# A change to a kernel

A Trainium2 kernel in Tile. Each change is traced through the code before it is run; then its result is given, and at the end why.

## The reference

~~~python
import numpy as np
def setup_inputs():
    batch, heads, seq, dim = 8, 12, 512, 64
    depth = int(np.log2(seq))
    return {
        "Q": np.random.randn(batch, heads, seq, dim).astype(np.float32),
        "K": np.random.randn(batch, heads, seq, dim).astype(np.float32),
        "V": np.random.randn(batch, heads, seq, dim).astype(np.float32),
    }
def reference(Q: np.ndarray, K: np.ndarray, V: np.ndarray) -> np.ndarray:
    batch, heads, seq, dim = Q.shape
    scale = 1.0 / np.sqrt(dim)
    mask = np.zeros((seq, seq))
    for i in range(seq):
        mask[i, i] = 1
        parent = i
        while parent > 0:
            parent = (parent - 1) // 2
            mask[i, parent] = 1
    scores = np.einsum('bhqd,bhkd->bhqk', Q, K) * scale
    scores = scores + (1 - mask) * (-1e9)
    weights = np.exp(scores - np.max(scores, axis=-1, keepdims=True))
    weights = weights / (np.sum(weights, axis=-1, keepdims=True) + 1e-10)
    return np.einsum('bhqk,bhkd->bhqd', weights, V).astype(np.float32)
import numpy as _np_drawn
_drawn = setup_inputs
def setup_inputs():
    _np_drawn.random.seed(105976188)
    return _drawn()
~~~

## The kernel

This version passes the check below.

~~~python
from contextlib import ExitStack
import numpy as np
import ml_dtypes
import concourse.bass as bass
import concourse.tile as tile
from concourse import bass_utils, mybir
from concourse._compat import with_exitstack
CODE = 2048.0
CODE_ROWS = 40
NOUT = 22
BEHIND = 48
UNITS = (
    ("A", 0), ("B", 0), ("L", 3), ("L", 1), ("A", 3), ("B", 3),
    ("T", 0), ("T", 3), ("T", 2), ("T", 1),
    ("A", 2), ("B", 2), ("L", 0), ("L", 2), ("A", 1), ("B", 1),
)
ROWS = {"T": 0, "L": 32, "A": 64, "B": 96}
TOP = 6
TILE2 = (0, 12, 10, 2)
SELF = (2, 3, 2, 3)
ORDER = (2, 0, 3, 1)
PLACE = (1, 3, 0, 2)
def _psum_unit(u):
    return 9 * (u % 2) + u // 2
def _slot_layout(t):
    found = sorted((_psum_unit(u), ROWS[kind]) for u, (kind, s) in enumerate(UNITS) if s == t)
    return [r for _, r in found], [u for u, _ in found]
def _nodes(u0):
    return np.concatenate(
        [4 * (ROWS[kind] + np.arange(32)) + t for kind, t in UNITS[u0:u0 + 4]]
    )
def _path(n):
    return [1.0 if c == "1" else -1.0 for c in bin(n + 1)[3:]]
def _mask_codes():
    k1 = np.zeros((64, 128), np.float32)
    q1 = np.zeros((64, 4, 128), np.float32)
    k2 = np.zeros((64, 128), np.float32)
    q2 = np.zeros((64, 4, 128), np.float32)
    def key(codes, row, bits, col, node):
        path = _path(node)
        assert len(path) <= bits
        codes[row:row + len(path), col] = np.array(path) * CODE
        codes[row + bits, col] = -len(path) * CODE
    def query(codes, row, bits, col, node):
        path = _path(node)[:bits]
        codes[(slice(row, row + len(path)),) + col] = path
        codes[(row + bits,) + col] = 1.0
    for c, node in enumerate(_nodes(TOP)):
        key(k1, 0, 7, c, node)
    for t in range(4):
        for c, node in enumerate(_nodes(TILE2[t])):
            key(k2, 10 * t, 9, c, node)
        for p in range(128):
            node = 4 * p + t
            query(q1, 0, 7, (PLACE[t], p), node)
            if p >= 32:
                query(q2, 10 * (SELF[t] if p < 64 else t), 9, (PLACE[t], p), node)
    return np.concatenate([k1, q1.reshape(64, -1), k2, q2.reshape(64, -1)], axis=1)
def _permutations():
    eye = np.eye(128, dtype=np.float32)
    out = [eye[:, r:r + 32] for r in (0, 64, 32, 96)]
    for t in range(4):
        out += [eye[:, r:r + 32] for r in _slot_layout(t)[0]]
    return np.concatenate(out, axis=1)
@with_exitstack
def kernel_body(
    ctx: ExitStack,
    tc: tile.TileContext,
    Q: bass.AP,
    K: bass.AP,
    V: bass.AP,
    out: bass.AP,
):
    nc = tc.nc
    B, H, S, D = Q.shape
    P = nc.NUM_PARTITIONS
    assert S == 512 and D == 64 and P == 128 and (B * H) % 4 == 0
    scale = float(1.0 / np.sqrt(D))
    NH = B * H
    NQ = NH // 4
    NP = 2 * NQ
    KB, VB = 8, 16
    assert NH % VB == 0
    fp32 = mybir.dt.float32
    bf16 = mybir.dt.bfloat16
    AF = mybir.ActivationFunctionType
    ALU = mybir.AluOpType
    Qr = Q.rearrange("b h (p t) d -> p (b h) (t d)", t=4)
    Kr = K.rearrange("b h (p t) d -> p (b h) (t d)", t=4)
    Vr = V.rearrange("b h (p t) d -> p (b h) (t d)", t=4)
    Or = out.rearrange("b h (p t) d -> p (b h) (t d)", t=4)
    perm_dram = nc.inline_tensor(_permutations().astype(ml_dtypes.bfloat16), name="tree_perms")
    code_dram = nc.inline_tensor(
        _mask_codes()[0:CODE_ROWS].astype(ml_dtypes.bfloat16), name="tree_codes"
    )
    ctx.enter_context(tc.manual_schedule())
    consts = ctx.enter_context(tc.tile_pool(name="consts", bufs=1))
    loads = ctx.enter_context(tc.tile_pool(name="loads", bufs=4))
    vloads = ctx.enter_context(tc.tile_pool(name="vloads", bufs=3))
    work = ctx.enter_context(tc.tile_pool(name="work", bufs=4))
    etpool = ctx.enter_context(tc.tile_pool(name="etpool", bufs=3))
    small = ctx.enter_context(tc.tile_pool(name="small", bufs=4))
    opool = ctx.enter_context(tc.tile_pool(name="opool", bufs=NOUT))
    psS = ctx.enter_context(tc.tile_pool(name="psS", bufs=1, space=bass.MemoryType.PSUM))
    psT = ctx.enter_context(tc.tile_pool(name="psT", bufs=1, space=bass.MemoryType.PSUM))
    psO = ctx.enter_context(tc.tile_pool(name="psO", bufs=1, space=bass.MemoryType.PSUM))
    ptile = consts.tile([P, 640], bf16)
    codes = consts.tile([P, 1280], bf16)
    first = {}
    for name, src in (("K", Kr), ("Q", Qr)):
        first[name] = consts.tile([P, 2, 4, D], fp32, name=f"first{name}")
    def first_load(eng, name, src):
        eng.dma_start(
            out=first[name][:, :, :, :].rearrange("p h t d -> p h (t d)"), in_=src[:, 0:2, :]
        )
    first_load(nc.sync, "K", Kr)
    nc.scalar.dma_start(out=ptile[:, :], in_=perm_dram.ap())
    first_load(nc.scalar, "Q", Qr)
    nc.sync.dma_start(out=codes[0:CODE_ROWS, :], in_=code_dram.ap())
    nc.sync.dma_start(out=codes[64:64 + CODE_ROWS, :], in_=code_dram.ap())
    qperm = ptile[:, 0:128]
    perms = [ptile[:, 128 + 128 * t:256 + 128 * t] for t in range(4)]
    k1code = codes[:, 0:128]
    q1code = codes[:, 128:640]
    k2code = codes[:, 640:768]
    q2code = codes[:, 768:1280]
    warm = small.tile([P, 1], fp32, name="warm")
    nc.vector.memset(warm[:, :], 0.0)
    nc.scalar.activation(out=warm[:, :], in_=warm[:, :], func=AF.Exp, scale=scale)
    NV = 2
    NE = 3
    vts, e2s = [], []
    for n in range(NE):
        e2_n = consts.tile([P, 2, 4, 128], bf16, name=f"e2_{n}")
        nc.vector.memset(e2_n[:, :, :, 0:32], 0.0)
        e2s.append(e2_n)
    for n in range(NV):
        vt_n = consts.tile([P, VB, 5, D + 2], bf16, name=f"vt{n}")
        nc.vector.memset(vt_n[:, :, :, D:D + 1], 1.0)
        vts.append(vt_n)
    qsts, ksts, vsts = {}, {}, {}
    qTs, kTs, kqps, obs, ets, ofs = {}, {}, {}, {}, {}, {}
    def load(kept, pool, name, size, src, h0, n):
        b = h0 // size
        if b not in kept:
            kept[b] = pool.tile([P, size, 4, D], bf16, name=name)
        nc.gpsimd.dma_start(
            out=kept[b][:, h0 % size:h0 % size + n, :, :].rearrange("p h t d -> p h (t d)"),
            in_=src[:, h0:h0 + n, :],
        )
    def load_qk(h0, n):
        load(ksts, loads, "kst", KB, Kr, h0, n)
        load(qsts, loads, "qst", KB, Qr, h0, n)
    def load_v(h0, n):
        load(vsts, vloads, "vst", VB, Vr, h0, n)
    def spread_top(o, h0=0, h1=VB):
        for j in range(4):
            nc.gpsimd.tensor_copy(
                out=vts[o % NV][32 * j:32 * j + 32, h0:h1, 0, 0:D],
                in_=vsts[o][0:32, h0:h1, UNITS[TOP + j][1], :],
            )
    def spread_leaves(o, r, h0, h1):
        p = 64 if r else 0
        nc.vector.tensor_copy(
            out=vts[o % NV][p:p + 64, h0:h1, 1 + r:4 + r:2, 0:D],
            in_=vsts[o][64:128, h0:h1, r:3 + r:2, :],
        )
    def spread_l7(o, quad, h0, h1):
        first, slot, step = ((2, 0, 3), (2, 2, -1), (1, 3, -3), (1, 1, 1))[quad]
        src = vsts[o][32:64, h0:h1, slot, :]
        src = bass.AP(
            src.tensor, src.offset, [list(src.ap[0]), list(src.ap[1]), [step * D, 2], [1, D]]
        )
        nc.vector.tensor_copy(
            out=vts[o % NV][32 * quad:32 * quad + 32, h0:h1, first:first + 3:2, 0:D], in_=src
        )
    def transpose_one(dst, i, a, t, units, st, perm):
        step = units[1] - units[0]
        if units[2] - units[1] == step:
            dst = dst[64 * a:64 * a + 64, units[0]:units[3] + 1:step, :]
        else:
            gap = units[2] - units[0]
            dst = dst[64 * a:64 * a + 64, units[0]:units[0] + 2 * gap, :].rearrange(
                "p (x y) c -> p x y c", x=2
            )[:, :, 0:2, :]
        nc.tensor.transpose(
            out=dst, in_=st[2 * i // KB][:, 2 * i % KB + a, t, :], identity=perm
        )
    def transpose(i):
        kqp = psT.tile([P, 2, 32, 32], bf16, name="kqp")
        kqps[i] = kqp
        for t in range(4):
            for a in range(2):
                transpose_one(kqp[:, 0, :, :], i, a, t, _slot_layout(t)[1], ksts, perms[t])
        for x, t in enumerate(ORDER):
            for a in range(2):
                transpose_one(
                    kqp[:, 1, :, :], i, a, t, [2 * x, 2 * x + 1, 2 * x + 9, 2 * x + 10],
                    qsts, qperm,
                )
    def evac(i):
        kq = work.tile([P, 2, 16, 32], bf16, name="kq")
        kTs[i] = kq[:, 0, :, :]
        qTs[i] = kq[:, 1, :, :].rearrange("p (t u) c -> p t (u c)", t=4)
        src = kqps[i][:, :, 0:18, :]
        src = bass.AP(
            src.tensor, src.offset,
            [list(src.ap[0]), [1024, 2], [32, 8], [9 * 32, 2], [1, 32]],
        )
        nc.vector.tensor_copy(
            out=kq[:, :, :, :].rearrange("p k (x y) c -> p k x y c", y=2), in_=src
        )
    def keys(i, a, u):
        return kTs[i][64 * a:64 * a + 64, u:u + 4, :].rearrange("p u c -> p (u c)")
    def scores1(i):
        sp = psS.tile([P, 2, 512], fp32, name="s1")
        for a in range(2):
            nc.tensor.matmul(
                out=sp[:, a, :], lhsT=k1code[64 * a:64 * a + CODE_ROWS, :],
                rhs=q1code[64 * a:64 * a + CODE_ROWS, :], start=True, stop=False,
            )
        for a in range(2):
            nc.tensor.matmul(
                out=sp[:, a, :], lhsT=keys(i, a, TOP),
                rhs=qTs[i][64 * a:64 * a + 64, :, :].rearrange("p t c -> p (t c)"),
                start=False, stop=True,
            )
        et = etpool.tile([P, 2, 4, 128], bf16, name="e1")
        nc.scalar.activation(
            out=et[:, :, :, :].rearrange("p a t c -> p (a t c)"),
            in_=sp[:, :, :].rearrange("p a c -> p (a c)"),
            func=AF.Exp, scale=scale,
        )
        ets[i] = et
    def scores2(i):
        sp = psS.tile([P, 2, 4, 128], fp32, name="s2")
        flat = sp[:, :, :, :].rearrange("p a t c -> p a (t c)")
        for a in range(2):
            nc.tensor.matmul(
                out=flat[:, a, 32:512], lhsT=k2code[64 * a:64 * a + CODE_ROWS, :],
                rhs=q2code[64 * a:64 * a + CODE_ROWS, 32:512], start=True, stop=False,
            )
        for t, lo, hi in ((2, 32, 192), (0, 192, 256), (3, 288, 448), (1, 448, 512)):
            for a in range(2):
                nc.tensor.matmul(
                    out=flat[:, a, lo:hi], lhsT=keys(i, a, TILE2[t]),
                    rhs=qTs[i][64 * a:64 * a + 64, :, :].rearrange("p t c -> p (t c)")[:, lo:hi],
                    start=False, stop=t == 1,
                )
        nc.scalar.activation(
            out=e2s[i % NE][:, :, :, 32:128].rearrange("p a t c -> p (a t) c"),
            in_=sp[:, :, :, 32:128].rearrange("p a t c -> p (a t) c"),
            func=AF.Exp, scale=scale,
        )
    def values(i):
        obs[i] = ob = psO.tile([P, 2, 512], fp32, name="ob")
        e1, e2, vt = ets[i], e2s[i % NE], vts[(2 * i // VB) % NV]
        def product(e, a, t, tile_v, lo=0, hi=128, **flags):
            nc.tensor.matmul(
                out=ob[lo:hi, a, 65 * t:65 * t + 65],
                lhsT=e[:, a, PLACE[t], lo:hi],
                rhs=vt[:, 2 * i % VB + a, tile_v, 0:D + 1],
                **flags,
            )
        for a in range(2):
            for t in range(4):
                product(e1, a, t, 0, start=t == 0, stop=False)
            for t in (2, 3):
                product(e2, a, t, 1 + t, start=False, stop=False)
        for a in range(2):
            for t in (0, 1):
                product(e2, a, t, 1 + SELF[t], 0, 64, start=False, stop=t == 1)
                product(e2, a, t, 1 + t, 64, 128, start=False, stop=t == 1)
    def norm(i):
        q, r = divmod(i, 2)
        if r == 0:
            ofs[q] = opool.tile([P, 4, 4, D], fp32, name="of")
        o4 = obs[i][:, :, 0:260].rearrange("p a (t c) -> p a t c", c=D + 1)
        rec = small.tile([P, 2, 4, 1], fp32, name="rec")
        nc.vector.reciprocal(out=rec[:, :, :, :], in_=o4[:, :, :, D:D + 1])
        nc.vector.tensor_tensor(
            out=ofs[q][:, 2 * r:2 * r + 2, :, :],
            in0=o4[:, :, :, 0:D],
            in1=rec[:, :, :, :].to_broadcast([P, 2, 4, D]),
            op=ALU.mult,
        )
    def store(eng, q, h0=0, n=4):
        eng.dma_start(
            out=Or[:, 4 * q + h0:4 * q + h0 + n, :],
            in_=ofs[q][:, h0:h0 + n, :, :].rearrange("p h t d -> p h (t d)"),
        )
    def pool_program():
        ops = [(load_qk, 2, 2), (load_v, 0, 4), (load_qk, 4, 4), (load_v, 4, 4)]
        ops += [(load_qk, 8, 4), (spread_top, 0, 0, 4), (load_v, 8, 8), (load_qk, 12, 4)]
        ops += [(spread_top, 0, 4, 8), (load_v, 16, 8), (load_qk, 16, 8), (spread_top, 0, 8, 16)]
        ops += [(load_v, 24, 8), (load_qk, 24, 8), (spread_top, 1, 0, 8)]
        ops += [(load_v, 32, 8), (load_v, 40, 8), (spread_top, 1, 8, 16), (load_qk, 32, 8)]
        stored = 0
        for h in range(40, NH, KB):
            ops.append((load_qk, h, KB))
            if h % VB == KB:
                if h + KB + VB <= NH:
                    ops += [(load_v, h + KB, KB), (load_v, h + VB, KB)]
                ops.append((spread_top, h // VB))
            while 4 * stored + 4 + BEHIND <= h + KB:
                ops.append((store, nc.gpsimd, stored))
                stored += 1
        ops += [(store, nc.gpsimd, q) for q in range(stored, NQ - 1)]
        return ops
    def ready(op, i):
        f, args = op[0], op[1:]
        if f is load_qk:
            return 2 * (i + 3) >= args[0] + args[1] - 4 * KB
        if f is load_v:
            return 2 * i >= args[0] + args[1] - 3 * VB
        if f is spread_top:
            return 2 * i >= VB * (args[0] + 1 - NV)
        return 2 * i >= 4 * (args[1] + 1)
    def spread_vector(i):
        todo = []
        if i == 0:
            todo = [(0, k, 0, 4) for k in range(6)]
        elif i == 1:
            todo = [(0, k, 4, 8) for k in range(6)]
        elif i in (2, 3):
            todo = [(0, k, 8, 16) for k in range(3 * i - 6, 3 * i - 3)]
        elif i < 12:
            todo = [(1, k, 8 * (i // 8), 8 * (i // 8) + 8) for k in ((0,), (1, 2), (3,), (4, 5))[i % 4]]
        elif i < 16:
            todo = [(2, k, 0, VB) for k in ((0,), (1, 2), (3,), (4, 5))[i % 4]]
        else:
            o, k = divmod(i + 6, 8)
            if 2 <= o < NH // VB and k < 6:
                todo = [(o, k, 0, VB)]
        for o, part, h0, h1 in todo:
            if part < 4:
                spread_l7(o, part, h0, h1)
            else:
                spread_leaves(o, part - 4, h0, h1)
    program = pool_program()
    def pool(i):
        while program and ready(program[0], i):
            op = program.pop(0)
            op[0](*op[1:])
    idle = consts.tile([P, 512], bf16)
    nc.vector.memset(idle[:, :], 0.0)
    spin = psS.tile([P, 2, 512], fp32, name="s1")
    for _ in range(7):
        nc.tensor.matmul(
            out=spin[:, 0, :], lhsT=idle[:, 0:128], rhs=idle[:, :], start=True, stop=True
        )
    for kept, name, src in ((ksts, "kst", "K"), (qsts, "qst", "Q")):
        kept[0] = loads.tile([P, KB, 4, D], bf16, name=name)
        nc.vector.tensor_copy(out=kept[0][:, 0:2, :, :], in_=first[src][:, :, :, :])
    pool(-1)
    transpose(0)
    evac(0)
    for i in range(NP + 1):
        if i < NP:
            scores1(i)
            scores2(i)
        if i >= 1:
            values(i - 1)
            norm(i - 1)
        for n in ([i + 1] if i < 2 else [3, 4] if i == 2 else [i + 2]):
            if n < NP:
                transpose(n)
                evac(n)
        spread_vector(i)
        pool(i)
        if i == NP - 1:
            store(nc.sync, NQ - 1, 0, 2)
    assert not program
    store(nc.sync, NQ - 1, 2, 1)
    store(nc.scalar, NQ - 1, 3, 1)
_INS = ['Q', 'K', 'V']
_OUTS = [((8, 12, 512, 64), 'float32')]
def kernel(**inputs):
    import numpy as _np
    import concourse.bacc as _bacc
    import concourse.tile as _tile
    from concourse import mybir as _mybir
    from concourse.bass_utils import run_bass_kernel_spmd as _run
    nc = _bacc.Bacc("TRN2", target_bir_lowering=False, num_devices=1)
    arrays, args = {}, []
    for name in _INS:
        a = _np.ascontiguousarray(inputs[name])
        if a.dtype.kind in "iu":
            a = a.astype(_np.int64)
        arrays[f"in_{name}_dram"] = a
        args.append(nc.dram_tensor(f"in_{name}_dram", a.shape, _mybir.dt.from_np(a.dtype), kind="ExternalInput").ap())
    for i, (shape, dtype) in enumerate(_OUTS):
        dt = _mybir.dt.from_np(_np.dtype(dtype))
        args.append(nc.dram_tensor(f"out_{i}_dram", shape, dt, kind="ExternalOutput").ap())
    with _tile.TileContext(nc) as tc:
        kernel_body(tc, *args)
    r = _run(nc, [arrays], core_ids=[0])
    got = tuple(r.results[0][f"out_{i}_dram"] for i in range(len(_OUTS)))
    return got[0]
~~~

## The check

Each version is built for the chip and then run in the instruction-level simulator with its race detector on. The run must end, and the outputs must be finite and agree with the reference within bounds. A version can fail by a data race, a semaphore race, a deadlock, NaN or inf, wrong values, a read of memory that it has not written, or a refusal by the build. The simulator fills memory that was never written with NaN and refuses most reads of bytes that still belong to an earlier tile. Tile gives a tile its slot at its first write; tiles of one tag take their slots in the order in which the code first writes them, while other ready work may be reordered; a deadlock over slots is found when the kernel is built.

## Change 1, to the kernel above

~~~diff
--- before.py
+++ after.py
@@ -8,7 +8,7 @@
 CODE = 2048.0
 CODE_ROWS = 40
 NOUT = 22
-BEHIND = 48
+BEHIND = 64
 UNITS = (
     ("A", 0), ("B", 0), ("L", 3), ("L", 1), ("A", 3), ("B", 3),
     ("T", 0), ("T", 3), ("T", 2), ("T", 1),
@@ -98,7 +98,7 @@
     loads = ctx.enter_context(tc.tile_pool(name="loads", bufs=4))
     vloads = ctx.enter_context(tc.tile_pool(name="vloads", bufs=3))
     work = ctx.enter_context(tc.tile_pool(name="work", bufs=4))
-    etpool = ctx.enter_context(tc.tile_pool(name="etpool", bufs=3))
+    etpool = ctx.enter_context(tc.tile_pool(name="etpool", bufs=4))
     small = ctx.enter_context(tc.tile_pool(name="small", bufs=4))
     opool = ctx.enter_context(tc.tile_pool(name="opool", bufs=NOUT))
     psS = ctx.enter_context(tc.tile_pool(name="psS", bufs=1, space=bass.MemoryType.PSUM))
@@ -128,7 +128,7 @@
     nc.vector.memset(warm[:, :], 0.0)
     nc.scalar.activation(out=warm[:, :], in_=warm[:, :], func=AF.Exp, scale=scale)
     NV = 2
-    NE = 3
+    NE = 4
     vts, e2s = [], []
     for n in range(NE):
         e2_n = consts.tile([P, 2, 4, 128], bf16, name=f"e2_{n}")
@@ -159,19 +159,19 @@
                 out=vts[o % NV][32 * j:32 * j + 32, h0:h1, 0, 0:D],
                 in_=vsts[o][0:32, h0:h1, UNITS[TOP + j][1], :],
             )
-    def spread_leaves(o, r, h0, h1):
+    def spread_leaves(o, r, h0, h1, on_scalar=0):
         p = 64 if r else 0
-        nc.vector.tensor_copy(
+        (nc.scalar.copy if on_scalar else nc.vector.tensor_copy)(
             out=vts[o % NV][p:p + 64, h0:h1, 1 + r:4 + r:2, 0:D],
             in_=vsts[o][64:128, h0:h1, r:3 + r:2, :],
         )
-    def spread_l7(o, quad, h0, h1):
+    def spread_l7(o, quad, h0, h1, on_scalar=0):
         first, slot, step = ((2, 0, 3), (2, 2, -1), (1, 3, -3), (1, 1, 1))[quad]
         src = vsts[o][32:64, h0:h1, slot, :]
         src = bass.AP(
             src.tensor, src.offset, [list(src.ap[0]), list(src.ap[1]), [step * D, 2], [1, D]]
         )
-        nc.vector.tensor_copy(
+        (nc.scalar.copy if on_scalar else nc.vector.tensor_copy)(
             out=vts[o % NV][32 * quad:32 * quad + 32, h0:h1, first:first + 3:2, 0:D], in_=src
         )
     def transpose_one(dst, i, a, t, units, st, perm):
@@ -290,18 +290,20 @@
             in_=ofs[q][:, h0:h0 + n, :, :].rearrange("p h t d -> p h (t d)"),
         )
     def pool_program():
-        ops = [(load_qk, 2, 2), (load_v, 0, 4), (load_qk, 4, 4), (load_v, 4, 4)]
-        ops += [(load_qk, 8, 4), (spread_top, 0, 0, 4), (load_v, 8, 8), (load_qk, 12, 4)]
-        ops += [(spread_top, 0, 4, 8), (load_v, 16, 8), (load_qk, 16, 8), (spread_top, 0, 8, 16)]
-        ops += [(load_v, 24, 8), (load_qk, 24, 8), (spread_top, 1, 0, 8)]
-        ops += [(load_v, 32, 8), (load_v, 40, 8), (spread_top, 1, 8, 16), (load_qk, 32, 8)]
+        ops = [(load_v, 0, 4), (load_qk, 2, 2), (load_qk, 4, 4), (load_v, 4, 4), (spread_top, 0, 0, 4)]
+        ops += [(load_qk, 8, 4), (load_v, 8, 8), (spread_top, 0, 4, 8), (load_qk, 12, 4), (load_qk, 16, 4)]
+        ops += [(spread_top, 0, 8, 16), (load_v, 16, 8), (load_qk, 20, 4), (load_qk, 24, 4), (load_v, 24, 8)]
+        ops += [(spread_top, 1, 0, 8), (load_qk, 28, 4), (load_v, 32, 8), (load_qk, 32, 8), (spread_top, 1, 8, 16)]
+        ops += [(load_v, 40, 8), (load_qk, 40, 8), (spread_top, 2, 0, 8)]
+        ops += [(load_v, 48, 8), (load_v, 56, 8), (load_qk, 48, 8), (spread_top, 2, 8, 16), (load_qk, 56, 8)]
+        ops += [(load_v, 64, 8), (load_v, 72, 8), (spread_top, 3), (load_qk, 64, 8)]
         stored = 0
-        for h in range(40, NH, KB):
+        for h in range(72, NH, KB):
             ops.append((load_qk, h, KB))
-            if h % VB == KB:
-                if h + KB + VB <= NH:
-                    ops += [(load_v, h + KB, KB), (load_v, h + VB, KB)]
-                ops.append((spread_top, h // VB))
+            if h == 72:
+                ops += [(load_v, 80, KB), (load_v, 88, KB), (spread_top, 4)]
+            if h == 88:
+                ops.append((spread_top, 5))
             while 4 * stored + 4 + BEHIND <= h + KB:
                 ops.append((store, nc.gpsimd, stored))
                 stored += 1
@@ -318,16 +320,15 @@
         return 2 * i >= 4 * (args[1] + 1)
     def spread_vector(i):
         todo = []
-        if i == 0:
-            todo = [(0, k, 0, 4) for k in range(6)]
-        elif i == 1:
-            todo = [(0, k, 4, 8) for k in range(6)]
-        elif i in (2, 3):
-            todo = [(0, k, 8, 16) for k in range(3 * i - 6, 3 * i - 3)]
-        elif i < 12:
-            todo = [(1, k, 8 * (i // 8), 8 * (i // 8) + 8) for k in ((0,), (1, 2), (3,), (4, 5))[i % 4]]
-        elif i < 16:
-            todo = [(2, k, 0, VB) for k in ((0,), (1, 2), (3,), (4, 5))[i % 4]]
+        deal = {
+            9: "1H01", 10: "1H23", 11: "1H45", 13: "2L01", 14: "2L23", 15: "2L45", 16: "2H01",
+            17: "2H23", 18: "2H4", 19: "2H5 3A0", 20: "3A1", 21: "3A2", 22: "3A3", 23: "3A4",
+            24: "3A5",
+        }
+        if i < 26:
+            for part in deal.get(i, "").split():
+                h0, h1 = {"L": (0, 8), "H": (8, 16), "A": (0, VB)}[part[1]]
+                todo += [(int(part[0]), int(k), h0, h1) for k in part[2:]]
         else:
             o, k = divmod(i + 6, 8)
             if 2 <= o < NH // VB and k < 6:
@@ -337,6 +338,12 @@
                 spread_l7(o, part, h0, h1)
             else:
                 spread_leaves(o, part - 4, h0, h1)
+    def early_copies(h0, n, k0, k1, on_scalar=0):
+        for k in range(k0, k1):
+            if k < 4:
+                spread_l7(h0 // VB, k, h0 % VB, h0 % VB + n, on_scalar)
+            else:
+                spread_leaves(h0 // VB, k - 4, h0 % VB, h0 % VB + n, on_scalar)
     program = pool_program()
     def pool(i):
         while program and ready(program[0], i):
@@ -352,20 +359,30 @@
     for kept, name, src in ((ksts, "kst", "K"), (qsts, "qst", "Q")):
         kept[0] = loads.tile([P, KB, 4, D], bf16, name=name)
         nc.vector.tensor_copy(out=kept[0][:, 0:2, :, :], in_=first[src][:, :, :, :])
-    pool(-1)
-    transpose(0)
-    evac(0)
-    for i in range(NP + 1):
+    act = {
+        "S": lambda i: (scores1(i), scores2(i)), "V": lambda i: (values(i), norm(i)),
+        "T": transpose, "E": evac, "P": pool, "C": early_copies,
+    }
+    for step in (
+        "P-1 T0 C0:4:0:2 E0 C0:4:2:4 S0 C0:4:4:6:1 T1 E1 S1 T2 E2 C4:4:0:4 V0 C4:4:4:6:1 S2 T3 E3 V1 P1",
+        "S3 T4 E4 V2 C8:8:0:2 P3",
+        "S4 T5 E5 V3 C8:8:2:4 P4",
+        "S5 T6 E6 V4 C8:8:4:6 P5",
+        "S6 T7 E7 V5 C16:8:0:2 P6",
+        "S7 T8 E8 V6 C16:8:2:4 P7",
+        "S8 T9 E9 V7 C16:8:4:6 T10 E10 P8",
+    ):
+        for word in step.split():
+            act[word[0]](*(int(x) for x in word[1:].split(":")))
+    for i in range(9, NP + 1):
         if i < NP:
             scores1(i)
             scores2(i)
-        if i >= 1:
-            values(i - 1)
-            norm(i - 1)
-        for n in ([i + 1] if i < 2 else [3, 4] if i == 2 else [i + 2]):
-            if n < NP:
-                transpose(n)
-                evac(n)
+        values(i - 1)
+        norm(i - 1)
+        if i + 2 < NP:
+            transpose(i + 2)
+            evac(i + 2)
         spread_vector(i)
         pool(i)
         if i == NP - 1:
~~~

### Trace

1. The diff, hunk by hunk.
 - `BEHIND` 48 to 64: the positions of the stores in the Pool program (`of`, 22 slots).
 - `etpool` bufs 3 to 4 (tag `e1`).
 - `NE` 3 to 4: one more `e2_n` constant tile, index `i % NE`.
 - `spread_leaves` and `spread_l7` gain `on_scalar`, choosing `nc.scalar.copy`.
 - `pool_program` is reordered: the loads of `kst`, `qst`, `vst` and the `spread_top` calls.
 - `spread_vector` gets the `deal` table for i < 26; new `early_copies`.
 - The first iterations become strings of steps (S, T, E, V, C, P); the loop starts at i = 9.

2. Space. Bytes per partition:
 - Constants: 1280 + 2560 + 4096 + 4×2048 + 2×10560 + 1024 = 38272.
 - `loads` 8×4096 = 32768; `vloads` 3×8192 = 24576; `work` 8192; `etpool` 4×2048 = 8192.
 - `small` about 256; `opool` 22×4096 = 90112.
 - The sum is about 202368. The Trainium skill's SBUF page gives about 208 KiB usable, or 212992, so this fits. PSUM tiles are unchanged.

3. Are `e1` and `e2` safe with the new step order? The steps issue S0, S1, V0, S2, V1, S3, V2, so S runs at most two ahead of V. Four `e1` slots and four `e2_n` cover that. Each `e2_n` gets its zero columns from `for n in range(NE)`. This closes.

4. Is the ScalarE copy legal? `C0:4:4:6:1` and `C4:4:4:6:1` call only `spread_leaves`, bf16 SBUF to SBUF, from partitions 64:128 to 0:64 or 64:128. The Trainium skill lists a plain copy among ScalarE's operations, and each operand takes its partitions from dim 0. Nothing refuses it.

5. Pool program coverage. `load_qk` covers 2-4, 4-8, 8-12, 12-16, 16-20, 20-24, 24-28, 28-32, then blocks of 8 to 96. `load_v` covers 0-4, 4-8, then blocks of 8 to 96. `spread_top` covers orders 0 to 5 whole. Complete.

6. Readiness. `load_qk` needs 2i >= end − 38, `load_v` needs 2i >= end − 48, `spread_top` needs 2i >= 16(o − 1).
 - `P-1` stops before `(spread_top, 1, 0, 8)`, since −2 >= 0 is false. It has filled `kst`/`qst` blocks 0 to 3 (four slots) and two `vst` tiles.
 - `P1` goes on through `(load_qk, 32, 8)`, which needs 2i >= 2. Block 4 takes block 0's slot, whose readers T0 to T3 all stand before `P1`.

7. `(load_qk, 40, 8)` needs 2i >= 10, so `P5` emits it. Block 5 takes block 1's slot, read by T4 to T7, yet only T6 stands before `P5`; `T7` comes in the next string. Is that a cycle? T7 needs block 1 (loaded in `P-1`) and the `kqp` slot that `E6` frees. E6 waits on nothing queued behind the stalled Pool load, so the Pool queue waits for T7 and T7 does not wait for it. No cycle.

8. `spread_top(2, 0, 8)` needs i >= 8, so it falls in `P8`, after `V7`, the last reader of order 0 in `vts[0]`. `load_v` 48, which reuses `vst` slot 0, follows it, after all order-0 copies. Both close.

9. Are stores late for `of`? The first store follows `load_qk` 72 (i = 21), V loads to 96 and `spread_top` 4 (i = 24). Tile 22 is first written by `norm(44)` at i = 45, long after stores 0 to 3. This closes.

10. The late `spread_vector` trips.
 - Order 1, heads 24-31: i = 9 to 11, read by `values(12)` at i = 13.
 - Order 2 low: i = 13 to 15, read by `values(16)` at i = 17. Order 2 high ends at 19, read by `values(20)` at 21.
 - Order 3 runs 19 to 24, read by `values(24)` at 25; its slot's last reader `values(15)` ran at 16.
 - Orders 4 and 5 run 26 to 31 and 34 to 39, read at 33 and 41.
 All precede their reads.

11. The early copies, with the same question: are all six parts of each head written before the `values` that reads it?
 - V0 and V1 (heads 0 to 3): `C0:4:0:2`, `C0:4:2:4`, `C0:4:4:6:1` stand before V0.
 - V2 and V3 (heads 4 to 7): `C4:4:0:4` precedes V0 and `C4:4:4:6:1` precedes S2. Closed.
 - V4: 2i % VB = 8, heads 8 and 9. `C8:8:0:2` stands in the S3 string and `C8:8:2:4` in the S4 string. The third string reads `"S5 T6 E6 V4 C8:8:4:6 P5"`, so parts 4 and 5 come after V4.

12. Does V4 read the bytes of parts 4 and 5? `spread_leaves` writes `vts[o % NV][p:p + 64, h0:h1, 1 + r:4 + r:2, 0:D]`: slots 1 and 3 on partitions 0:64, and slots 2 and 4 on 64:128. `spread_l7` covers the complement: quads 0 and 1 write slots 2 and 4 on 0:64; quads 2 and 3 write slots 1 and 3 on 64:128. So neither covers the other.
 `product` reads `rhs=vt[:, 2 * i % VB + a, tile_v, 0:D + 1]` on all 128 partitions for tiles 1 to 4, so it takes in the leaves.

13. Could something earlier have filled them? The set-up memset writes only `vt_n[:, :, :, D:D + 1]`. `spread_top` writes slot 0. `deal` has no order-0 entry. `vts[0]` is being used for the first time. So for heads 8 and 9, half of columns 0:64 of slots 1 to 4 has never been written when V4 is traced.
 Dependencies follow code order, so the later `C8:8:4:6` becomes a write after V4's read. A zero weight in `e2` would not help, since the fill is NaN.

14. Other strings. V5 to V7 follow `C8:8:4:6`. `C16:8:4:6` stands before V8, which runs at i = 9. The fault is confined to V4.

15. Weighing. Slots, space, late spreads and stores hold. V4 is certain to read leaf rows of `vts[0]` that nothing has written, on every schedule that keeps the code's dependencies. It is an ordered read, not a race. The NaN in the output would be its consequence. The forecast is a read of unwritten memory, with NaN as the other possible label.

Verdict before the run: it reads memory that it has not written, or goes out of bounds (chance of passing: 3 in 100).

### Result

The version read memory that it had not written, or went out of bounds.

~~~text
RuntimeError: Attempt to read data for sbuf tensor vt0_107 (id: 15) accessed memory that's partially uninitialized
~~~

## Trying a fix

Steps 11 to 13 found this fault. The message's `vt0_107` is `vts[0]`, and "partially uninitialized" fits heads 8 and 9, whose parts 4 and 5 the S5 string writes after `V4`. A repair must put `C8:8:4:6` ahead of `V4`; no other string has the slip.

~~~diff
--- before.py
+++ after.py
@@ -368,5 +368,5 @@
         "S3 T4 E4 V2 C8:8:0:2 P3",
         "S4 T5 E5 V3 C8:8:2:4 P4",
-        "S5 T6 E6 V4 C8:8:4:6 P5",
+        "S5 T6 E6 C8:8:4:6 V4 P5",
         "S6 T7 E7 V5 C16:8:0:2 P6",
         "S7 T8 E8 V6 C16:8:2:4 P7",
~~~

With the swap, all six parts of heads 8 to 15 precede `V4`, so its reads become ordered after the writes. The copies read `vst` 0, whose heads 8 to 15 `P-1` loads, and no copy waits for `V4`, so no cycle arises. No tile or byte is added. The remaining risk is a fault that the early stop hid; as for the `P5` load that waits for `T7`, by the code nothing before `T7` waits for it. Chance of passing: 92 in 100.

The patched version passed the check.

The pass confirms the cause and that the load at `P5` ahead of `T7` does not deadlock; the patched version was not run on a chip. The swap cures the fault and undoes nothing of the change. In code order `norm(4)` now stands behind the two leaf copies on the Vector engine. The end of the S4 string, after `C8:8:2:4`, would also come before `V4`.

## Why change 1 failed

A copy listed after its reader cannot feed it: dependencies follow code order, and a plain matmul's read of bytes never written is refused, a failure that the check lists. Before the change `spread_vector` wrote heads 8 to 15, all six parts, at i = 2 and 3, while `values(4)` ran at i = 5.

On a chip the output would likely be wrong too (inferred, not run): the PE would contract over bytes nobody wrote, and leaf keys carry nonzero weight.

The trace in hindsight. Steps 11 to 13 decided it, with the right cause. Three statements are false and one stops short, none load-bearing. Step 6, "It has filled `kst`/`qst` blocks 0 to 3": `(load_qk, 28, 4)` follows `(spread_top, 1, 0, 8)`, so block 3 holds only heads 24 to 27 then. Step 6, "`P1` goes on through `(load_qk, 32, 8)`", stops short: `P1` also emits `(spread_top, 1, 8, 16)` and `(load_v, 40, 8)`, which both need 2i >= 0. Step 7, "yet only `T6` stands before `P5`": `T4`, `T5` and `T6` all stand before it, and only `T7` comes after; the argument there rests on `T7` alone. Step 11, "third string": the S5 string is the fourth. The space sum, 202368, recounts correctly. The result settles the doubt that step 15 left, which was the label: the read was refused before any NaN reached the output. The patched version keeps `load_qk` 40 at `P5`, so its pass bears out step 7: that order builds and runs to the end. No second fault showed.

To carry over. When per-iteration copies are rewritten as a hand-listed step order, check for each consumer that every part of its operand is listed before it, and that the parts together cover all partitions and slots it reads.
